# A change to a kernel

A Trainium2 kernel in raw Bass. Each change is traced through the code before it is run; then its result is given, and at the end why.

## The inputs

From the reference program:

~~~python
D_MODEL = 1024
BATCH = 1
SEQ = 256
DEPTH = 2
ATT_HEADS = 8
ATT_QK_DIM = 64
ATT_V_DIM = 2 * ATT_QK_DIM
ATT_QK_WIDTH = ATT_HEADS * 2 * ATT_QK_DIM
ATT_WIDTH = ATT_HEADS * ATT_V_DIM
Q_BLOCK = 128
ROPE_THETA = 10000.0
LAMBDA_STD = 0.1
CONV_WIDTH = D_MODEL
CONV_TAPS = 31
CONV_LN_EPS = 1e-5
RWKV_WIDTH = D_MODEL
RWKV_HEAD_DIM = 64
RWKV_HEADS = RWKV_WIDTH // RWKV_HEAD_DIM
DECAY_LORA = 64
AAA_LORA = 64
GATE_LORA = 128
RWKV_GN_EPS = 64e-5
ATT_IN = 2 * ATT_QK_WIDTH + ATT_WIDTH
CONV_IN = 2 * CONV_WIDTH
RWKV_IN = 3 * RWKV_WIDTH + DECAY_LORA + AAA_LORA + GATE_LORA
N_BRANCH = 3
GATE_IN = N_BRANCH * D_MODEL
C_IN = ATT_IN + CONV_IN + RWKV_IN + GATE_IN
PEER_HEADS = 8
PEER_TOPK = 16
N_KEYS = 128
N_EXPERTS = N_KEYS * N_KEYS
PEER_QUERY_DIM = 256
PEER_HALF = PEER_QUERY_DIM // 2
PEER_CHUNK = 128
NORM_EPS = 1e-6
MAX_POS_OFFSET = 4096
kernel_name = "hybrid_gated_diffattn_conformer_rwkv7_peer"
~~~

The reference program's inputs, by name, type and shape:

~~~text
x: float32 [1, 256, 1024]
c: float32 [1, 1024]
positions: int32 [1, 256]
w_ada: float32 [2, 1024, 6144]
b_ada: float32 [2, 6144]
norm1_g: float32 [2, 1024]
w_in: float32 [2, 1024, 11520]
lam_q1: float32 [2, 64]
lam_k1: float32 [2, 64]
lam_q2: float32 [2, 64]
lam_k2: float32 [2, 64]
att_head_g: float32 [2, 8, 128]
w_att_o: float32 [2, 1024, 1024]
conv_w: float32 [2, 31, 1024]
conv_b: float32 [2, 1024]
conv_ln_g: float32 [2, 1024]
conv_ln_b: float32 [2, 1024]
w_conv_o: float32 [2, 1024, 1024]
rwkv_mu: float32 [2, 3328]
rwkv_w0: float32 [2, 1024]
rwkv_w2: float32 [2, 64, 1024]
rwkv_a0: float32 [2, 1024]
rwkv_a2: float32 [2, 64, 1024]
rwkv_g2: float32 [2, 128, 1024]
rwkv_k_k: float32 [2, 1024]
rwkv_k_a: float32 [2, 1024]
rwkv_r_k: float32 [2, 16, 64]
rwkv_gn_g: float32 [2, 1024]
rwkv_gn_b: float32 [2, 1024]
w_rwkv_o: float32 [2, 1024, 1024]
w_out: float32 [2, 1024, 1024]
norm2_g: float32 [2, 1024]
peer_w_q: float32 [2, 1024, 2048]
peer_key1: float32 [2, 128, 128]
peer_key2: float32 [2, 128, 128]
peer_u: float32 [2, 16384, 1024]
peer_v: float32 [2, 16384, 1024]
final_g: float32 [1024]
~~~

## The kernel

This version passes the check below. Parts that the changes do not touch are left out, as marked.

~~~python
from contextlib import ExitStack
import concourse.bass as bass
from concourse import mybir
import numpy as np
P = 128
T = 256
D = 1024
KD = D // P
TT = T // P
DEPTH = 2
H = 8
RH = 16
HN = 64
# ... lines 14 to 25 left out
LORA = CONV_O + N_O
RWKV_O = LORA + 1
W_OUT = RWKV_O + N_O
W_Q = W_OUT + N_O
PEER = W_Q + H * 2 * P // T
CHUNKS = KEYS
PAIRS = CHUNKS // 2
# ... lines 33 to 38 stand in the diff
                  ("ln_g", 8), ("ln_b", 8), ("mu", 26), ("w0", 8), ("a0", 8), ("k_k", 8), ("k_a", 8), ("r_k", 8),
                  ("gn_g", 8), ("gn_b", 8), ("lam", 256), ("lam_init", 2), ("keys", 256)):
    PRM[_name] = (_n, _n + _w)
    _n += _w
# ... lines 43 to 55 stand in the diff
LO_IN_TAIL = 20
TOP_AT = sum(LO_IN_HEAD)
ROUTE_AT = TOP_AT + LO_IN_TAIL - 1
# ... lines 59 to 62 left out
    for tt in range(TT):
        at = 2 * (c - GATE_AT[tt])
# ... lines 65 to 69 left out
def constants():
    c = np.zeros((P, N_CST), np.float32)
    def put(name, a):
        c[:, CST[name][0]:CST[name][1]] = a
    i, j = np.arange(P)[:, None], np.arange(P)[None, :]
    put("ident", i == j)
    put("ones", 1.0)
# ... lines 77 to 84 stand in the diff
    put("inv_freq", (np.float32(10000.0) ** (-(np.arange(32, dtype=np.float32)) / 32))[np.arange(P) % 32][:, None])
    put("eps", np.array([[EPS, LN_EPS, GN_EPS]]) + 0 * i)
    return c
# ... lines 88 to 95 left out
class Chain:
    def __init__(self, eng, sem):
        self.eng, self.sem, self.n = eng, sem, 0
    def join(self, ins):
        self.sent(ins)
        self.settle()
    def sent(self, ins):
        self.n += 1
        ins.then_inc(self.sem, 1)
    def settle(self):
        self.eng.wait_ge(self.sem, self.n)
def build(nc, stream, prm_dram, cst_dram, pos_dram, c_dram, fg_dram, x_dram, out_dram):
    F32, F32R, I32, U32 = mybir.dt.float32, mybir.dt.float32r, mybir.dt.int32, mybir.dt.uint32
    ACT, ALU = mybir.ActivationFunctionType, mybir.AluOpType
    X = mybir.AxisListType.X
    with ExitStack() as ctx:
        def sb(name, shape, dt=F32):
            return ctx.enter_context(nc.sbuf_tensor(name, shape, dt))
        def sem(name):
            return ctx.enter_context(nc.semaphore(name))
# ... lines 116 to 120 left out
        hT = sb("hT", [P, KD, T])
# ... lines 122 to 129 left out
        rstd = sb("rstd", [P, T])
        small = sb("small", [P, 256])
        route = sb("route", [P, 3, T])
        ps = ctx.enter_context(nc.psum_tensor("ps", [P, 8, 512], F32))
        def K(name):
            return cst[:, CST[name][0]:CST[name][1]]
# ... lines 136 to 138 left out
        def view(off, *shape):
            n = int(np.prod(shape))
            ap = R[:, off:off + n]
            if len(shape) == 1:
# ... lines 143 to 148 stand in the diff
        gates = view(0, 24, T)
        merged = view(6144, KD, T)
        rw = view(8192, 26, T)
# ... lines 152 to 159 left out
        at = view(26352, 2, T)
# ... lines 161 to 166 left out
        AR = view(23040, KD, TT, 2, P)
        Bh, Kh = view(27136, KD, T), view(29184, KD, T)
        kkT = view(0, KD, T)
        bonus, yT = view(0, KD, T), view(2048, KD, T)
        rv = view(8192 + 4096, KD, T)
# ... lines 172 to 178 stand in the diff
        rhs_u = hT[:, 4:6, :].rearrange("p a (b c) -> p (a b) c", c=HN)[:, 0:8, :]
        uu = hT[:, 6:8, :].rearrange("p a (b c) -> p (a b) c", c=HN)[:, 0:8, :]
        smid = view(32256, 4, HN)
# ... lines 182 to 191 left out
        seli = view(11520, TT * H, 16)
        ab = view(11776, 2, T)
        abf = view(12288, 2, T)
# ... lines 195 to 202 stand in the diff
        def peer(name, off, *shape, dt=F32R):
            return over(region_at, name, off, *shape, dt=dt)
        zh_hi, zh_lo = over(hot_at, "zh_hi", 0, KD, T), peer("zh_lo", 28928, KD, T)
        zw_hi, zw_lo = peer("zw_hi", 0, 3, KD, T), over(ring_at, "zw_lo", 0, SLOTS, KD, T)
        u_hi, u_lo = peer("u_hi", 16384, U_DEEP, D), peer("u_lo", 19456, U_DEEP, D)
        h_hi, h_lo = peer("h_hi", 22528, KD, T), peer("h_lo", 24576, KD, T)
        act_s = view(26624, 4, T)
        v_hi, v_lo = peer("v_hi", 0, V_DEEP, D), peer("v_lo", 4096, V_DEEP, D)
# ... lines 211 to 216 stand in the diff
        ada_acc = sb("ada_acc", [P, 8])
        stag = sb("stag", [P, 2, 3, 16])
        zero = sb("zero", [P, P])
        landed = [sem(f"block_landed{s}") for s in range(SLOTS)]
        used = sem("block_used")
        bank_read = [sem(f"bank_read{b}") for b in range(4)]
        pe_ch, act_ch, dve_ch, pool_ch = sem("pe_own"), sem("act_own"), sem("dve_own"), sem("pool_own")
        prm_in = sem("prm_landed")
        stage = sem("stage_done")
# ... lines 226 to 232 stand in the diff
                 "decays", "centred", "top_shifted", "top_exp", "route_ready", "staged", "c_silu", "zh_hi", "zh_split", "kk_unit",
                 "kh_ready", "zw_hi", "zw_lo", "half_stored", "rest_stored", "u_hi",
                 "u_lo", "v_hi", "v_lo", "w_raw", "w_hi", "w_split", "mixed", "h_split")
        S = {n: sem(n) for n in names}
        layer_done, layer_go, seen = sem("layer_done"), sem("layer_go"), sem("layer_seen")
# ... lines 238 to 245 stand in the diff
        def bank(n):
            return gi(n) % 4
        def bank_wait(eng, n):
            if gi(n) // 4:
                eng.wait_ge(bank_read[bank(n)], gi(n) // 4)
        def was_read(eng, n):
            eng.wait_ge(bank_read[bank(n)], gi(n) // 4 + 1)
        def pair(n):
            return ps[:, bank(n), :].rearrange("p (a t) -> p a t", a=2)
        def gate_blocks(u, place):
# ... lines 256 to 261 stand in the diff
            def meet(self):
                self.k += 1
                self.eng.drain().then_inc(stage, 1)
                self.eng.wait_ge(stage, 4 * self.k)
# ... lines 266 to 278 left out
        def _(sp):
            sp.dma_start(cst[:, :], cst_dram).then_inc(cst_in, 16)
            sp.dma_start(small[:, :].bitcast(I32), pos_dram).then_inc(cst_in, 16)
            sp.dma_start(fg[:, :], fg_dram).then_inc(cst_in, 16)
            sp.dma_start(xT[:, :, :], x_dram).then_inc(cst_in, 16)
            with sp.Fori(0, DEPTH) as l:
                sp.dma_start(prm[:, :], prm_dram[l]).then_inc(prm_in, 16)
# ... lines 286 to 292 stand in the diff
                def load(n):
                    sp.dma_start(ring[:, n % SLOTS, :], stream[l * BLOCKS + n]).then_inc(landed[n % SLOTS], 16)
                def store_act(c):
                    sp.wait_ge(S["s_gelu"], c + 1)
                    sp.dma_start(act_dram[c], act_s[:, c % 4, :]).then_inc(act_out[c % 4], 16)
                def load_rows(c):
                    if c >= ROWS_DEEP:
                        sp.wait_ge(S["w_raw"], c - ROWS_DEEP + 1)
                    i = c % ROWS_DEEP
# ... lines 302 to 308 stand in the diff
                    sp.wait_ge(S["u_lo"], 2 * (p - SLOTS) + 2)
                    load(PEER + p)
# ... lines 311 to 313 left out
                sp.wait_ge(S["rest_stored"], 16)
                for c in range(ROWS_DEEP):
                    load_rows(c)
                for p in range(PAIRS, PAIRS + SLOTS):
                    sp.wait_ge(S["u_lo"], 2 * (p - SLOTS) + 2)
# ... lines 319 to 323 left out
                for q in range(SLOTS, PAIRS):
                    sp.wait_ge(S["v_lo"], 2 * (q - SLOTS) + 2)
# ... lines 326 to 332 left out
            sp.wait_ge(S["normed"], 1)
            sp.dma_start(out_dram, hT[:, :, :]).then_inc(stored, 16)
            sp.wait_ge(stored, 16)
        @block.tensor
        def _(pe):
            mm = nc.tensor.matmul
            def arrived(n):
                pe.wait_ge(landed[n % SLOTS], 16 * (n // SLOTS + 1))
            def project(n, src, token_major=False):
# ... lines 342 to 350 left out
                ins.then_inc(used, 1)
            def project_split(n, token_major=False):
# ... lines 353 to 363 left out
                ins.then_inc(used, 1)
# ... lines 365 to 378 left out
            with pe.Fori(0, DEPTH) as l:
# ... lines 380 to 386 left out
                for u in range(8):
# ... lines 388 to 391 left out
                    for g4 in range(4):
                        rows = slice(32 * g4, 32 * g4 + 32)
# ... lines 394 to 430 left out
                for m in range(4):
                    if m:
                        pe.wait_ge(S["lora_read"], m)
                    for a in range(2):
# ... lines 435 to 438 left out
                        ins = mm(ps[:, 6, o], lw[:, 1, cols], rw[:, 25, :], start=True, stop=True)
                    ins.then_inc(S["lora_mm"] if m < 3 else used, 1)
                st.meet()
                head_sums(yT, head_ones)
# ... lines 443 to 448 stand in the diff
                    src = rv if u < 4 else (Bh if u < 6 else Kh)
                    for q in range(4):
                        if u < 4:
                            tt, m = u // 2, (u % 2) * 4 + q
                        else:
                            tt, m = 0, (u % 2) * 4 + q
# ... lines 455 to 462 stand in the diff
                        if g * GRP + s >= 4:
                            pe.wait_ge(S["pairs_masked"], g * GRP + s - 3)
# ... lines 465 to 484 stand in the diff
                                    o, c0 = half * 2 + s // 2, (s % 2) * 2 * P
                                    mm(ps[:, o, c0:c0 + P], XY[:, q, 1, :], Z1[:, q, :], start=True, stop=True)
                                    ins = mm(ps[:, o, c0 + P:c0 + 2 * P], Z1[:, q, :], XY[:, q, 1, :], start=True, stop=True)
                                else:
                                    ins = mm(ps[:, half * 2, s * P:(s + 1) * P], Z1[:, q, :], XY[:, q, 1, :], start=True, stop=True)
                            ins.then_inc(S["dxy_mm"], 1)
# ... lines 491 to 517 stand in the diff
                                hb = HN * (h % 2)
                                o = ps[hb:hb + HN, 7, (s // 2) * HN:(s // 2 + 1) * HN]
# ... lines 520 to 525 stand in the diff
                head_sums(yT, head_ones)
                pe.wait_ge(S["gn_squares"], 1)
                head_sums(sg, head_ones)
# ... lines 529 to 601 left out
        def _(act):
            A = nc.scalar.activation
            def norm_root(count):
                A(sqx, xT[:, :, :], ACT.Square).then_inc(S["squares"], 1)
                act.wait_ge(S["sumsq"], count)
                A(rstd[:, :], ps[:, 4, 0:T], ACT.Sqrt, bias=eps[0], scale=1.0 / D).then_inc(S["root"], 1)
            act.wait_ge(cst_in, 64)
            act.wait_ge(first, 1)
            A(sin2[:, 0, :], sin2[:, 0, :], ACT.Sin)
            A(cos2[:, 0, :], cos2[:, 0, :], ACT.Sin).then_inc(first, 1)
            with act.Fori(0, DEPTH) as l:
                st, ch = Stages(act), Chain(act, act_ch)
                act.wait_ge(c_in, 16)
# ... lines 615 to 618 left out
                def block_hi(n):
                    if n >= Z_GATE:
                        return
                    act.wait_ge(landed[n % SLOTS], 16 * (n // SLOTS + 1))
                    if n >= Z + 3:
                        act.wait_ge(used, n - 2)
                    A(zw_hi[:, (n - Z) % 3], blk[n % SLOTS], ACT.Copy).then_inc(S["zw_hi"], 1)
# ... lines 626 to 630 left out
                for n in range(Z, Z_GATE):
                    if not Z_QK <= n < Z_V:
                        act.wait_ge(used, n + 1)
# ... lines 634 to 638 left out
                    elif n < Z_QK:
# ... lines 640 to 642 left out
                        A(zraw[:, i % 2, :, 1:T + 1], pair(n), ACT.Copy).then_inc(bank_read[bank(n)], 1)
                    elif n >= Z_V:
                        i = n - Z_V
                        A(vtok[:, :, i * T:(i + 1) * T], pair(n), ACT.Copy).then_inc(bank_read[bank(n)], 1)
                    block_hi(n + 3)
                st.meet()
                def gate(n):
                    i = n - Z_GATE
                    act.wait_ge(used, n + 1)
                    A(gates[:, 2 * i:2 * i + 2, :], pair(n), ACT.Sigmoid).then_inc(bank_read[bank(n)], 1)
                for u in range(8):
# ... lines 654 to 665 left out
                    A(atT[:, :, 0:tt + 1, :], ps[:, 6:8, T:].rearrange("p j (k q) -> p j k q", k=2)[:, :, 0:tt + 1, :],
                      ACT.Copy).then_inc(S["maps_T_copied"], 1)
# ... lines 668 to 670 left out
                    A(ao[:, 2 * b:2 * b + 2, tt * P:(tt + 1) * P],
                      ps[:, 4, T:].rearrange("p (j q) -> p j q", j=2), ACT.Copy).then_inc(S["att_out_copied"], 1)
# ... lines 673 to 679 left out
                A(rstd[:, :], ps[:, 4, 0:T], ACT.Sqrt, bias=eps[1], scale=1.0 / D).then_inc(S["root"], 1)
# ... lines 681 to 685 left out
                for m in range(4):
                    if m < 3:
                        act.wait_ge(S["lora_mm"], m + 1)
                    else:
                        act.wait_ge(used, LORA + 1)
# ... lines 691 to 700 left out
                A(Bh, Ls, ACT.Exp, scale=DECAY)
                for k in range(KD):
                    A(AR[:, k, :, 1, :], Ls[:, k, :].rearrange("p (t q) -> p t q", t=TT), ACT.Exp, scale=-DECAY)
# ... lines 704 to 709 stand in the diff
                        dst = vt[:, u // 2, (u % 2) * 512:(u % 2 + 1) * 512]
                    else:
# ... lines 712 to 718 stand in the diff
                                .then_inc(S["z1_copied"], 1)
# ... lines 720 to 728 stand in the diff
                st.meet()
                act.wait_ge(S["centred"], 1)
# ... lines 731 to 736 left out
                for h in range(H + 1):
                    if h < H:
                        n = W_Q + h
                        act.wait_ge(used, n + 1)
                        A(q2[:, 2 * h:2 * h + 2, :], pair(n), ACT.Copy).then_inc(bank_read[bank(n)], 1)
                    if h:
                        act.wait_ge(S["key_mm"], h)
                        A(scs[:, h - 1, :, :], ps[:, 4 + (h - 1) % 4, :].rearrange("p (a t) -> p a t", a=4), ACT.Copy).then_inc(S["key_read"], 1)
                def u_high(c):
                    n = PEER + c // 2
                    act.wait_ge(landed[n % SLOTS], 16 * (n // SLOTS + 1))
                    if c >= U_DEEP:
                        act.wait_ge(S["s_ready"], c - U_DEEP + 1)
                    A(u_hi[:, c % U_DEEP, :], ring[:, n % SLOTS, (c % 2) * D:(c % 2 + 1) * D], ACT.Copy).then_inc(S["u_hi"], 1)
                def v_high(c):
                    n = PEER + PAIRS + c // 2
                    act.wait_ge(landed[n % SLOTS], 16 * (n // SLOTS + 1))
                    if c >= V_DEEP:
                        act.wait_ge(S["mixed"], c - V_DEEP + 1)
                    A(v_hi[:, c % V_DEEP, :], ring[:, n % SLOTS, (c % 2) * D:(c % 2 + 1) * D], ACT.Copy).then_inc(S["v_hi"], 1)
                def gelu(c):
                    if c >= 4:
                        act.wait_ge(act_out[c % 4], 16 * (c // 4))
                    act.wait_ge(S["s_ready"], c + 1)
                    A(act_s[:, c % 4, :], ps[:, c % 4, 0:T], ACT.Gelu).then_inc(S["s_gelu"], 1)
                def gate_copy(s):
# ... lines 763 to 766 left out
                    A(C[:, :, t:t + 4], ps[:, 4 + s % 4, :].rearrange("p (t i) -> p i t", t=4), ACT.Copy).then_inc(S["gates_copied"], 1)
# ... lines 768 to 798 left out
        def _(dve):
# ... lines 800 to 813 left out
            own = sem("dve_first")
# ... lines 815 to 829 left out
            vec.tensor_scalar(cos2[:, 0, :], cos2[:, 0, :], lim, -lim, ALU.min, ALU.max).then_inc(first, 1)
            dve.wait_ge(first, 2)
            vec.tensor_copy(cos2[:, 1, :], cos2[:, 0, :])
            vec.tensor_scalar(sin2[:, 1, :], sin2[:, 0, :], -1.0, None, ALU.mult).then_inc(first, 1)
            dve.wait_ge(first, 3)
            with dve.Fori(0, DEPTH) as l:
                st, ch = Stages(dve), Chain(dve, dve_ch)
                dve.wait_ge(prm_in, 16)
                lam = V("lam").rearrange("p (a b c) -> p a b c", a=2, b=2)
                prod = small[:, 128:256].rearrange("p (a c) -> p a c", a=2)
                ch.join(vec.tensor_tensor(prod, lam[:, :, 0, :], lam[:, :, 1, :], ALU.mult))
                vec.tensor_reduce(small[:, 100:102], prod, X, ALU.add).then_inc(S["lam_sum"], 1)
# ... lines 842 to 919 left out
                for i in range(8):
# ... lines 921 to 925 left out
                    vec.tensor_tensor(ropet[:, i % 2, 1, :, :], pair(n), sin2[:, :, :], ALU.mult).then_inc(bank_read[bank(n)], 1)
# ... lines 927 to 939 left out
                for u in range(8):
# ... lines 941 to 950 left out
                    vec.tensor_reduce(small[:, 0:4], sc[:, :, 0:nk], X, ALU.max, negate=True).then_inc(S["masked"], 1)
# ... lines 952 to 979 left out
                for i in range(4):
                    n = ATT_O + i
                    dve.wait_ge(used, n + 1)
                    vec.tensor_tensor(merged[:, 2 * i:2 * i + 2, :], pair(n), gates[:, 2 * i:2 * i + 2, :], ALU.mult)\
                        .then_inc(bank_read[bank(n)], 1)
# ... lines 985 to 992 left out
                for i in range(4):
                    n = CONV_O + i
                    t = csq[:, 2 * i:2 * i + 2, :]
                    dve.wait_ge(used, n + 1)
                    if i == 0:
                        was_read(dve, ATT_O + 3)
                    vec.tensor_tensor(t, pair(n), gates[:, 8 + 2 * i:10 + 2 * i, :], ALU.mult).then_inc(bank_read[bank(n)], 1)
# ... lines 1000 to 1032 left out
                for k in range(KD):
                    v4 = lambda b: b[:, k, :].rearrange("p (t q) -> p t q", t=TT)
                    vec.tensor_tensor(AR[:, k, :, 1, :], AR[:, k, :, 1, :], v4(rk), ALU.mult)
                    ins = vec.scalar_tensor_tensor(AR[:, k, :, 0, :], AR[:, k, :, 0, :], -1.0, v4(kkT), ALU.mult, ALU.mult)
                dve.wait_ge(S["kh_ready"], 1)
                ch.join(vec.tensor_tensor(Bh, Bh, ga, ALU.mult))
# ... lines 1039 to 1062 stand in the diff
                                    .then_inc(S["dxy_added"], 1)
                            else:
# ... lines 1065 to 1073 stand in the diff
                    for s in range(4):
                        h = 4 * g + s
                        hb = HN * (h % 2)
                        ins = vec.tensor_scalar(smid[hb:hb + HN, s, :], ps[hb:hb + HN, 7, (s // 2) * HN:(s // 2 + 1) * HN],
# ... lines 1078 to 1083 stand in the diff
                vec.scalar_tensor_tensor(yT, banks, -1.0 / HN, yT, ALU.mult, ALU.add).then_inc(S["centred"], 1)
                dve.wait_ge(S["root"], 3)
                ch.join(vec.reciprocal(Ls, Ls))
# ... lines 1087 to 1092 left out
                for i in range(4):
                    n = RWKV_O + i
                    t = sg[:, 2 * i:2 * i + 2, :]
                    dve.wait_ge(used, n + 1)
                    vec.tensor_tensor(t, pair(n), gates[:, 16 + 2 * i:18 + 2 * i, :], ALU.mult).then_inc(bank_read[bank(n)], 1)
# ... lines 1098 to 1100 left out
                for i in range(4):
                    n = W_OUT + i
                    dve.wait_ge(used, n + 1)
# ... lines 1104 to 1106 left out
                    ins.then_inc(bank_read[bank(n)], 1)
# ... lines 1108 to 1111 left out
                vec.tensor_tensor(h_lo[:, :, :], hT[:, :, :], h_hi[:, :, :].bitcast(F32), ALU.subtract).then_inc(S["h_split"], 1)
# ... lines 1113 to 1196 left out
                def one_hot(s):
                    r, u, at_ring = s // 4, 4 * (s % 4), 4 * (s % 2)
                    if s % 4 == 0:
                        if s == 0:
                            dve.wait_ge(S["route_copied"], 1)
                        vec.tensor_copy(stag[:, r % 2], route[:, :, 16 * r:16 * r + 16]).then_inc(S["staged"], 1)
# ... lines 1203 to 1212 left out
                def weigh(c):
                    dve.wait_ge(row_in[c % ROWS_DEEP], 32 * (c // ROWS_DEEP + 1))
# ... lines 1215 to 1250 left out
        def _(pool):
            gp = nc.gpsimd
            with pool.Fori(0, DEPTH) as l:
# ... lines 1254 to 1256 left out
                gp.memset(upad[:, :, 0:TAPS - 1], 0.0).then_inc(S["zeroed"], 1)
                for _ in range(5):
                    st.meet()
                pool.wait_ge(S["kk_unit"], 1)
                gp.tensor_tensor(ga, ga, kkT, ALU.mult)
# ... lines 1262 to 1279 stand in the diff
def lay_out(inputs):
    f = lambda n: np.asarray(inputs[n])
    L = DEPTH
    stream = np.empty((L * BLOCKS, P, BLK), np.float32)
# ... lines 1284 to 1299 left out
    for l in range(L):
# ... lines 1301 to 1303 left out
        for at, name in ((ATT_O, "w_att_o"), (CONV_O, "w_conv_o"), (RWKV_O, "w_rwkv_o"), (W_OUT, "w_out"), (W_Q, "peer_w_q")):
# ... lines 1305 to 1310 left out
        two = lambda a: a.reshape(PAIRS, 2, P, D).transpose(0, 2, 1, 3).reshape(PAIRS, P, BLK)
        s[PEER:PEER + PAIRS] = two(u.transpose(0, 3, 2, 1))
        s[PEER + PAIRS:] = two(f("peer_v")[l])
        def put(name, a):
            prm[l, :, PRM[name][0]:PRM[name][1]] = a
# ... lines 1316 to 1345 left out
~~~

## The check

Each version is built for the chip and then run in the instruction-level simulator with its race detector on. The run must end, and the outputs must be finite and agree with the reference within bounds. A version can fail by a data race, a semaphore race, a deadlock, NaN or inf, wrong values, a read of memory that it has not written, or a refusal by the build. The simulator fills memory that was never written with NaN and refuses most reads of bytes that still belong to an earlier tile.

## Change 1, to the kernel above

~~~diff
--- before.py
+++ after.py
@@ -33,6 +33,7 @@
 BLOCKS = PEER + CHUNKS
 SLOTS = 4
 BLK = KD * T
+RELAY = RWKV_O + SLOTS
 PRM = {}
 _n = 0
 for _name, _w in (("b_ada", 48), ("norm1_g", 8), ("norm2_g", 8), ("att_g", 8), ("conv_w", TAPS * 8), ("conv_b", 8),
@@ -43,13 +44,15 @@
 N_PRM = _n
 CST = {}
 _n = 0
-for _name, _w in (("ident", 128), ("ones", 128), ("head_ones", 128), ("pair_mask", 512), ("merge_mask", 7 * 128),
+for _name, _w in (("ident", 128), ("ones", 128), ("head_ones", 128), ("pair_mask", 512), ("merge_mask", 3 * 128), ("block_mask", 8),
                   ("causal", 256), ("iota", 128), ("scan_keep", 256), ("inv_freq", 1), ("eps", 3)):
     CST[_name] = (_n, _n + _w)
     _n += _w
 N_CST = _n
-LEVELS = 7
+SUB = 16
+LEVELS = 3
 GRP = 8
+HALF_MATS = 16
 TAPS_AT_CONV, TAPS_AT_RWKV, TAPS_AT_QK, TAPS_AT_V = 4, 13, 3, 6
 U_DEEP, V_DEEP, ROWS_DEEP = 3, 4, 4
 LO_IN_HEAD = (0, 0, 1, 2, 6, 6, 6, 6)
@@ -77,8 +80,9 @@
     put("head_ones", i // HN == j // HN)
     strict, incl = (i < j), (i <= j)
     put("pair_mask", np.concatenate([strict, incl, strict, incl], 1))
-    levels = [((i // (2 * b) == j // (2 * b)) & (i // b % 2 == 0) & (j // b % 2 == 1)) for b in (1, 2, 4, 8, 16, 32, 64)]
+    levels = [((i // (2 * b) == j // (2 * b)) & (i // b % 2 == 0) & (j // b % 2 == 1)) for b in (16, 32, 64)]
     put("merge_mask", np.concatenate(levels, 1))
+    put("block_mask", i // SUB == np.arange(P // SUB)[None, :])
     put("causal", np.concatenate([np.zeros((P, P)), np.where(j <= i, 0.0, -3.0e38)], 1))
     put("iota", j + 0 * i)
     put("scan_keep", (np.arange(T)[None, :] % P != 0) + 0 * i)
@@ -143,6 +147,13 @@
                 return ap
             names = "abcd"[:len(shape)]
             return ap.rearrange(f"p ({' '.join(names)}) -> p {' '.join(names)}", **{k: s for k, s in zip(names, shape)})
+        hot_at = -(-nc.sbuf_base // 32) * 32
+        hot = sb("hot", [P, 2, 8, P])
+        Wl = sb("small_inverse", [P, HALF_MATS, 2, SUB])
+        def hot_part(off, *shape):
+            flat = hot[:, :, :, :].rearrange("p a b c -> p (a b c)")[:, off:off + int(np.prod(shape))]
+            names = "abcd"[:len(shape)]
+            return flat.rearrange(f"p ({' '.join(names)}) -> p {' '.join(names)}", **{k: s for k, s in zip(names, shape)})
         ident, ones, head_ones = K("ident"), K("ones"), K("head_ones")
         blk = [ring[:, s, :].rearrange("p (k m) -> p k m", k=KD) for s in range(SLOTS)]
         eps = [cst[:, CST["eps"][0] + i:CST["eps"][0] + i + 1] for i in range(3)]
@@ -172,7 +183,12 @@
         vt = view(8192, TT, D)
         bt = view(8192 + 2048, D)
         kt = view(8192 + 3072, D)
-        Gm = view(14848, GRP, 4, P)
+        Gm = ((view(14848, 4, 4, P), view(16896, 4, 4, P)),
+              (view(12288, 4, 4, P), hot_part(0, 4, 4, P)))
+        pre = (hot_part(0, HALF_MATS, P), hT[:, :, :].rearrange("p k (a c) -> p (k a) c", a=2))
+        Ub = view(14336, 2, SUB, SUB)
+        YX = route[:, 0:2, :].rearrange("p a (r c) -> p a r c", r=SUB)
+        ytmp = rstd[:, :]
         XY = view(18944, GRP, 2, P)
         Z1 = view(31232, GRP, P)
         Ct = hT[:, 0:4, :].rearrange("p a (b c) -> p (a b) c", b=2)
@@ -195,8 +211,6 @@
         i12 = view(12800, TT, 3, P)
         eq = view(0, 2, T, 16)
         C = view(0, KEYS, P)
-        hot_at = -(-nc.sbuf_base // 32) * 32
-        hot = sb("hot", [P, 2, 8, P])
         act_w = hot[:, 0, 0:4, :].rearrange("p a c -> p (a c)").rearrange("p (n t) -> p n t", n=2)
         def over(at, name, off, *shape, dt=F32R):
             return nc.alloc_sbuf_tensor_at(name, [P, *shape], dt, offset=at + 4 * off)
@@ -211,6 +225,8 @@
         c_row, a_row = view(8192, ROWS_DEEP, T), view(9216, ROWS_DEEP, T)
         w_hi, w_lo = over(hot_at, "w_hi", 512, 2, T), over(hot_at, "w_lo", 1024, 2, T)
         gates_dram = nc.dram_tensor("gate_rows", (KEYS, P, T), F32, kind="Internal").ap()
+        diag_dram = nc.dram_tensor("diag_blocks", (2, P // SUB, HALF_MATS, SUB, SUB), F32, kind="Internal").ap()
+        small_dram = nc.dram_tensor("small_inverses", (2, P // SUB, HALF_MATS, 2, SUB, SUB), F32, kind="Internal").ap()
         act_dram = nc.dram_tensor("act_rows", (KEYS, P, T), F32, kind="Internal").ap()
         c_row1 = view(4096, D)
         ada_prod = view(5120, 8, D)
@@ -226,7 +242,7 @@
         names = ("squares", "sumsq", "root", "h_ready", "ada_sum", "zraw_read", "glu_ready", "rope_added", "scores",
                  "scores_read", "masked", "probs", "maps", "maps_T", "maps_T_copied", "att_out", "att_out_copied", "head_root",
                  "lora_mm", "lora_read", "tok_T", "tok_T_copied", "pairs_mm", "pairs_masked", "z1_mm", "z1_copied", "ct_ready",
-                 "dxy_mm", "dxy_added", "rhs_mm", "rhs_copied", "u_mm", "u_copied", "y_mm", "y_copied", "s_mm", "s_copied",
+                 "dxy_mm", "dxy_added", "pre_mm", "pre_copied", "small_done", "expanded", "rhs_mm", "rhs_copied", "u_mm", "u_copied", "y_mm", "y_copied", "s_mm", "s_copied",
                  "key_mm", "key_read", "route_T", "route_copied", "hot_ready", "gates_mm", "gates_copied", "s_ready", "s_gelu",
                  "acc_ready", "red_mm", "kk_root", "zeroed", "lam_sum", "lam_exp", "att_squares", "conv_act", "lora_act",
                  "gn_squares", "ln_squares", "bonus_prod", "rwkv_out", "merged_ready", "normed", "ln_affine", "decay_sums",
@@ -238,8 +254,12 @@
         cst_in, first, stored = sem("cst_landed"), sem("first_steps"), sem("stored")
         c_in = sem("c_landed")
         row_in = [sem(f"rows_landed{i}") for i in range(ROWS_DEEP)]
+        diag_out = [sem(f"diag_stored{i}") for i in range(2)]
+        diag_in = sem("diag_landed")
+        small_out = sem("small_stored")
+        small_in = sem("small_landed")
         act_out = [sem(f"act_stored{i}") for i in range(4)]
-        cleared = [c_in, *row_in, *act_out, *landed, used, *bank_read, pe_ch, act_ch, dve_ch, pool_ch, prm_in, stage, *S.values()]
+        cleared = [c_in, *diag_out, diag_in, small_out, small_in, *row_in, *act_out, *landed, used, *bank_read, pe_ch, act_ch, dve_ch, pool_ch, prm_in, stage, *S.values()]
         block = ctx.enter_context(nc.Block())
         def gi(n):
             return n - Z if n < LORA else n - Z - 1
@@ -256,6 +276,10 @@
             if place == 0:
                 return [Z_GATE + (u if u < 4 else 4 + 2 * (u - 4))]
             return [Z_GATE + 5 + 2 * (u - 4)] if u >= 4 else []
+        def own_half(b):
+            def one(s):
+                return ps[:, b, s * P + s % 2 * HN:s * P + s % 2 * HN + HN]
+            return bass.AP(one(0).tensor, one(0).offset, [one(0).ap[0], [2 * P, 2], [P + HN, 2], [1, HN]])
         class Stages:
             def __init__(self, eng):
                 self.eng, self.k = eng, 0
@@ -286,7 +310,7 @@
                 sp.dma_start(c_row1, c_dram).then_inc(c_in, 16)
                 for n in range(SLOTS):
                     sp.dma_start(ring[:, n, :], stream[l * BLOCKS + n]).then_inc(landed[n], 16)
-                with sp.Fori(1, PEER // SLOTS) as g:
+                with sp.Fori(1, RELAY // SLOTS) as g:
                     for j in range(SLOTS):
                         sp.wait_ge(used, g * SLOTS + (j - SLOTS + 1))
                         sp.dma_start(ring[:, j, :], stream[l * BLOCKS + g * SLOTS + j]).then_inc(landed[j], 16)
@@ -302,7 +326,26 @@
                     sp.wait_ge(act_out[c % 4], 16 * (c // 4 + 1))
                     sp.dma_start(c_row[:, i, :], gates_dram[c]).then_inc(row_in[i], 16)
                     sp.dma_start(a_row[:, i, :], act_dram[c]).then_inc(row_in[i], 16)
-                for n in range(PEER // SLOTS * SLOTS, PEER + SLOTS):
+                for n in range(RELAY // SLOTS * SLOTS, RELAY):
+                    sp.wait_ge(used, n - SLOTS + 1)
+                    load(n)
+                for i in range(2):
+                    sp.wait_ge(S["pre_copied"], 4 * i + 4)
+                    for b in range(P // SUB):
+                        rows = slice(SUB * b, SUB * b + SUB)
+                        sp.dma_start(diag_dram[i, b].rearrange("q r c -> r q c"), pre[i][rows, :, rows]).then_inc(diag_out[i], 16)
+                    sp.wait_ge(diag_out[i], 16 * (P // SUB))
+                    sp.dma_start(Ub[:, i], diag_dram[i].rearrange("b q r c -> (b q) r c")).then_inc(diag_in, 16)
+                for i in range(2):
+                    sp.wait_ge(S["small_done"], i + 1)
+                    sp.dma_start(small_dram[i].rearrange("b q a r c -> (b q) a r c"), YX).then_inc(small_out, 16)
+                    sp.wait_ge(small_out, 16 * i + 16)
+                    if i:
+                        sp.wait_ge(S["expanded"], 4)
+                    for b in range(P // SUB):
+                        rows = slice(SUB * b, SUB * b + SUB)
+                        sp.dma_start(Wl[rows], small_dram[i, b].rearrange("q a r c -> r q a c")).then_inc(small_in, 16)
+                for n in range(RELAY, PEER + SLOTS):
                     sp.wait_ge(used, n - SLOTS + 1)
                     load(n)
                 for p in range(SLOTS, PAIRS):
@@ -443,6 +486,15 @@
                 pe.wait_ge(S["bonus_prod"], 1)
                 head_sums(yT, head_ones)
                 st.meet()
+                for i in range(2 * HALF_MATS):
+                    tt, p = i % 4 // 2, i // GRP * 2 + i % 2
+                    hb = HN * (i // 4 % 2)
+                    rows, toks = slice(hb, hb + HN), slice(tt * P, (tt + 1) * P)
+                    if i >= HALF_MATS and i % 4 == 0:
+                        pe.wait_ge(S["pre_copied"], i // 4 - 3)
+                    ins = mm(ps[:, i // 4 % 4, i % 4 * P:(i % 4 + 1) * P], Bh[rows, p, toks], AR[rows, p, tt, 0, :], start=True, stop=True)
+                    if i % 4 == 3:
+                        ins.then_inc(S["pre_mm"], 1)
                 for u in range(8):
                     if u:
                         pe.wait_ge(S["tok_T_copied"], u)
@@ -455,8 +507,9 @@
                         ins = nc.tensor.transpose(ps[:, 4, q * P:(q + 1) * P], src[:, m, tt * P:(tt + 1) * P], ident)
                     ins.then_inc(S["tok_T"], 1)
                 pe.wait_ge(S["tok_T_copied"], 8)
-                for g in range(4):
-                    for s in range(GRP):
+                pe.wait_ge(S["pre_copied"], 8)
+                def pairs(g, *which):
+                    for s in which if g < 4 else ():
                         tt, h = s // 4, 4 * g + s % 4
                         hb, p = HN * (h % 2), h // 2
                         rows, toks = slice(hb, hb + HN), slice(tt * P, (tt + 1) * P)
@@ -465,20 +518,23 @@
                         rhs = AR[rows, p, tt, :, :].rearrange("p a b -> p (a b)")
                         mm(ps[:, s % 4, 0:T], Bh[rows, p, toks], rhs, start=True, stop=True)
                         mm(ps[:, s % 4, T:2 * T], Kh[rows, p, toks], rhs, start=True, stop=True).then_inc(S["pairs_mm"], 1)
+                pairs(0, *range(GRP))
+                for g in range(4):
                     pe.wait_ge(S["pairs_masked"], (g + 1) * GRP)
                     for lev in range(LEVELS):
                         for half in range(2):
                             e = (g * LEVELS + lev) * 2 + half
                             pe.wait_ge(S["ct_ready"], e + 1)
-                            if e >= 2:
+                            if lev == 0:
+                                pe.wait_ge(S["expanded"], 2 * g + half + 1)
+                            else:
                                 pe.wait_ge(S["dxy_added"], e - 1)
                             for s in range(4):
                                 q = half * 4 + s
-                                ins = mm(ps[:, 4 + half, s * P:(s + 1) * P], Ct[:, q, :], XY[:, q, 0, :] if lev else ident,
-                                         start=True, stop=True)
+                                ins = mm(ps[:, 4 + half, s * P:(s + 1) * P], Ct[:, q, :], XY[:, q, 0, :], start=True, stop=True)
                             ins.then_inc(S["z1_mm"], 1)
-                        for half in range(2 if lev else 0):
-                            pe.wait_ge(S["z1_copied"], (g * (LEVELS - 1) + lev - 1) * 2 + half + 1)
+                        for half in range(2):
+                            pe.wait_ge(S["z1_copied"], (g * LEVELS + lev) * 2 + half + 1)
                             for s in range(4):
                                 q = half * 4 + s
                                 if lev < LEVELS - 1:
@@ -491,27 +547,24 @@
                     pe.wait_ge(S["dxy_added"], (g + 1) * LEVELS * 2)
                     for tt in range(TT):
                         e = g * TT + tt
+                        G = Gm[g % 2][tt]
                         for s in range(4):
-                            h, q = 4 * g + s, tt * 4 + s
-                            o = ps[:, 6, s * HN:(s + 1) * HN]
-                            ins = mm(o, Gm[:, q, 2, :], vt[:, tt, h * HN:(h + 1) * HN], start=True, stop=tt == 0)
+                            h = 4 * g + s
+                            o = ps[:, 6, s * P:(s + 1) * P]
+                            two = vt[:, tt, h // 2 * P:(h // 2 + 1) * P]
+                            ins = mm(o, G[:, s, 2, :], two, start=True, stop=tt == 0)
                             if tt:
+                                o = ps[:, 6, s * P + h % 2 * HN:s * P + (h % 2 + 1) * HN]
                                 ins = mm(o, AR[:, h // 2, tt, 0, :], smid[:, s, :], start=False, stop=True)
                         ins.then_inc(S["rhs_mm"], 1)
+                        pairs(g + 1, 4 * tt)
                         pe.wait_ge(S["rhs_copied"], e + 1)
                         for s in range(4):
-                            ins = mm(ps[:, 7, s * HN:(s + 1) * HN], XY[:, tt * 4 + s, 1, :], rhs_u[:, s, :], start=True, stop=True)
+                            two = rhs_u[:, s // 2 * 2:s // 2 * 2 + 2, :].rearrange("p s i -> p (s i)")
+                            ins = mm(ps[:, 7, s * P:(s + 1) * P], XY[:, tt * 4 + s, 1, :], two, start=True, stop=True)
                         ins.then_inc(S["u_mm"], 1)
+                        pairs(g + 1, 4 * tt + 1)
                         pe.wait_ge(S["u_copied"], e + 1)
-                        for s in range(4):
-                            h, q = 4 * g + s, tt * 4 + s
-                            hb = HN * (h % 2)
-                            o = ps[hb:hb + HN, 6, (s // 2) * P:(s // 2 + 1) * P]
-                            mm(o, vt[:, tt, h * HN:(h + 1) * HN], Gm[:, q, 3, :], start=True, stop=False)
-                            ins = mm(o, uu[:, s, :], Gm[:, q, 1, :], start=False, stop=tt == 0)
-                            if tt:
-                                ins = mm(o, smid[:, s, :], AR[:, h // 2, tt, 1, :], start=False, stop=True)
-                        ins.then_inc(S["y_mm"], 1)
                         if tt == 0:
                             for s in range(4):
                                 h = 4 * g + s
@@ -520,6 +573,17 @@
                                 mm(o, bt[:, h * HN:(h + 1) * HN], uu[:, s, :], start=True, stop=False)
                                 ins = mm(o, kt[:, h * HN:(h + 1) * HN], vt[:, 0, h * HN:(h + 1) * HN], start=False, stop=True)
                             ins.then_inc(S["s_mm"], 1)
+                        for s in range(4):
+                            h = 4 * g + s
+                            hb = HN * (h % 2)
+                            o = ps[hb:hb + HN, 6, (s // 2) * P:(s // 2 + 1) * P]
+                            mm(o, vt[:, tt, h * HN:(h + 1) * HN], G[:, s, 3, :], start=True, stop=False)
+                            ins = mm(o, uu[:, s, :], G[:, s, 1, :], start=False, stop=tt == 0)
+                            if tt:
+                                ins = mm(o, smid[:, s, :], AR[:, h // 2, tt, 1, :], start=False, stop=True)
+                        ins.then_inc(S["y_mm"], 1)
+                        pairs(g + 1, 4 * tt + 2, 4 * tt + 3)
+                        if tt == 0:
                             pe.wait_ge(S["s_copied"], g + 1)
                         pe.wait_ge(S["y_copied"], e + 1)
                 st.meet()
@@ -704,6 +768,10 @@
                     A(AR[:, k, :, 0, :], sg[:, k, :].rearrange("p (t q) -> p t q", t=TT), ACT.Exp, scale=-DECAY)
                 A(small[:, 64:72], small[:, 56:64], ACT.Exp, scale=-DECAY).then_inc(S["decays"], 1)
                 st.meet()
+                for i in range(8):
+                    act.wait_ge(S["pre_mm"], i + 1)
+                    A(pre[i // 4][:, i % 4 * 4:i % 4 * 4 + 4, :], ps[:, i % 4, :].rearrange("p (s q) -> p s q", s=4), ACT.Copy)\
+                        .then_inc(S["pre_copied"], 1)
                 for u in range(8):
                     act.wait_ge(S["tok_T"], u + 1)
                     if u < 4:
@@ -712,7 +780,7 @@
                         dst = (bt if u < 6 else kt)[:, (u % 2) * 512:(u % 2 + 1) * 512]
                     A(dst, ps[:, 4, :], ACT.Copy).then_inc(S["tok_T_copied"], 1)
                 for g in range(4):
-                    for lev in range(1, LEVELS):
+                    for lev in range(LEVELS):
                         for half in range(2):
                             act.wait_ge(S["z1_mm"], (g * LEVELS + lev) * 2 + half + 1)
                             A(Z1[:, half * 4:half * 4 + 4, :], ps[:, 4 + half, :].rearrange("p (s q) -> p s q", s=4), ACT.Copy)\
@@ -720,9 +788,11 @@
                     for tt in range(TT):
                         e = g * TT + tt
                         act.wait_ge(S["rhs_mm"], e + 1)
-                        A(rhs_u[:, 0:4, :], ps[:, 6, 0:T].rearrange("p (s i) -> p s i", s=4), ACT.Copy).then_inc(S["rhs_copied"], 1)
+                        if e == 0:
+                            act.wait_ge(diag_out[1], 16 * (P // SUB))
+                        A(rhs_u[:, 0:4, :].rearrange("p (j a) i -> p j a i", a=2), own_half(6), ACT.Copy).then_inc(S["rhs_copied"], 1)
                         act.wait_ge(S["u_mm"], e + 1)
-                        A(uu[:, 0:4, :], ps[:, 7, 0:T].rearrange("p (s i) -> p s i", s=4), ACT.Copy).then_inc(S["u_copied"], 1)
+                        A(uu[:, 0:4, :].rearrange("p (j a) i -> p j a i", a=2), own_half(7), ACT.Copy).then_inc(S["u_copied"], 1)
                         act.wait_ge(S["y_mm"], e + 1)
                         A(yT[:, 2 * g:2 * g + 2, tt * P:(tt + 1) * P], ps[:, 6, 0:T].rearrange("p (s q) -> p s q", s=2),
                           ACT.Copy).then_inc(S["y_copied"], 1)
@@ -1039,24 +1109,41 @@
                 dve.wait_ge(S["red_mm"], 5)
                 ch.join(vec.tensor_tensor(bonus, ps[:, 4:8, :].rearrange("p b (a t) -> p (b a) t", a=2), kv, ALU.mult))
                 st.meet()
-                for g in range(4):
-                    for s in range(GRP):
+                Ys, Xs = YX[:, 0, :, :], YX[:, 1, :, :]
+                def substitute(i, first, last):
+                    if first == 1:
+                        if i:
+                            dve.wait_ge(small_out, 16 * i)
+                        ch.join(vec.memset(Ys, 0.0))
+                        dve.wait_ge(diag_in, 16 * i + 16)
+                        vec.memset(YX[:, 0, :, :].rearrange("p r c -> p (r c)")[:, 0::SUB + 1], 1.0)
+                        ch.join(vec.tensor_copy(Ys[:, 0:1, 1:2], Ub[:, i, 0:1, 1:2]))
+                    for c in range(max(first, 2), last):
+                        prod = ytmp[:, 0:c * c].rearrange("p (k j) -> p k j", k=c)
+                        column = Ub[:, i, 0:c, c].rearrange("p (o j) -> p o j", o=1).broadcast_to([P, c, c])
+                        ch.join(vec.tensor_tensor(prod, Ys[:, 0:c, 0:c], column, ALU.mult))
+                        ch.join(vec.tensor_reduce(Ys[:, 0:c, c], prod, X, ALU.add))
+                    if last == SUB:
+                        vec.tensor_copy(Xs, Ys.rearrange("p r c -> p c r")).then_inc(S["small_done"], 1)
+                def mask_pairs(g, *which):
+                    for s in which if g < 4 else ():
                         e = g * GRP + s
                         dve.wait_ge(S["pairs_mm"], e + 1)
-                        if s == 0 and g:
-                            dve.wait_ge(S["y_mm"], 2 * g)
-                        vec.tensor_tensor(Gm[:, s, :, :], ps[:, s % 4, :].rearrange("p (a q) -> p a q", a=4),
+                        if s == 0 and g == 1:
+                            dve.wait_ge(diag_out[0], 16 * (P // SUB))
+                        if s == 0 and g >= 2:
+                            dve.wait_ge(S["y_mm"], 2 * g - 2)
+                        vec.tensor_tensor(Gm[g % 2][s // 4][:, s % 4], ps[:, s % 4, :].rearrange("p (a q) -> p a q", a=4),
                                           K("pair_mask").rearrange("p (a q) -> p a q", a=4), ALU.mult).then_inc(S["pairs_masked"], 1)
+                mask_pairs(0, *range(4))
+                substitute(0, 1, SUB)
+                mask_pairs(0, *range(4, GRP))
+                ch.join(vec.memset(smid, 0.0))
+                for g in range(4):
                     for lev in range(LEVELS):
                         for half in range(2):
                             hs = slice(half * 4, half * 4 + 4)
-                            if lev == 0:
-                                idb = ident.rearrange("p (o q) -> p o q", o=1).broadcast_to([P, 4, P])
-                                dve.wait_ge(S["z1_mm"], g * LEVELS * 2 + half + 1)
-                                vec.tensor_tensor(XY[:, hs, 0, :], ps[:, 4 + half, :].rearrange("p (s q) -> p s q", s=4), idb, ALU.add)
-                                vec.tensor_tensor(XY[:, hs, 1, :], Ct[:, hs, :], idb, ALU.add).then_inc(S["dxy_added"], 1)
-                                continue
-                            dve.wait_ge(S["dxy_mm"], (g * (LEVELS - 1) + lev - 1) * 2 + half + 1)
+                            dve.wait_ge(S["dxy_mm"], (g * LEVELS + lev) * 2 + half + 1)
                             if lev < LEVELS - 1:
                                 xy = XY[:, hs, :, :].rearrange("p s a q -> p (s a q)")
                                 vec.tensor_tensor(xy, xy, ps[:, half * 2:half * 2 + 2, :].rearrange("p b n -> p (b n)"), ALU.add)\
@@ -1065,9 +1152,9 @@
                                 vec.tensor_tensor(XY[:, hs, 1, :], XY[:, hs, 1, :], ps[:, half * 2, :].rearrange("p (s q) -> p s q", s=4),
                                                   ALU.add).then_inc(S["dxy_added"], 1)
                         dve.wait_ge(S["dxy_added"], (g * LEVELS + lev) * 2 + 2)
-                    if g == 0:
-                        ins = vec.memset(smid, 0.0)
-                        ch.join(ins)
+                        if g == 0:
+                            substitute(1, *((1, 7), (7, 12), (12, SUB))[lev])
+                    mask_pairs(g + 1, 0, 1)
                     dve.wait_ge(S["s_mm"], g + 1)
                     if g:
                         dve.wait_ge(S["y_mm"], 2 * g)
@@ -1078,6 +1165,7 @@
                                                 small[hb:hb + HN, 64 + h // 2:65 + h // 2], None, ALU.mult)
                     ins.then_inc(S["s_copied"], 1)
                     dve.wait_ge(S["s_copied"], g + 1)
+                    mask_pairs(g + 1, *range(2, GRP))
                 st.meet()
                 banks = ps[:, 4:8, :].rearrange("p b (a t) -> p (b a) t", a=2)
                 dve.wait_ge(S["red_mm"], 6)
@@ -1262,18 +1350,32 @@
                 pool.wait_ge(S["decays"], 1)
                 gp.tensor_tensor(Kh, rw[:, 8:16, :], Bh, ALU.mult).then_inc(S["kh_ready"], 1)
                 st.meet()
+                def expand(g, half):
+                    if g:
+                        pool.wait_ge(S["u_mm"], 2 * g - 1 + half)
+                    pool.wait_ge(small_in, 16 * (P // SUB) * (g // 2 + 1))
+                    for j in range(4):
+                        own = Wl[:, (g % 2) * GRP + j % 2 * 4 + half * 2 + j // 2, :, :].rearrange("p a (o c) -> p a o c", o=1).broadcast_to([P, 2, P // SUB, SUB])
+                        where = K("block_mask").rearrange("p (z b o) -> p z b o", z=1, o=1).broadcast_to([P, 2, P // SUB, SUB])
+                        ins = gp.tensor_tensor(XY[:, half * 4 + j, ::-1, :].rearrange("p a (b c) -> p a b c", c=SUB), own, where, ALU.mult)
+                    ins.then_inc(S["expanded"], 1)
+                def level_part(g, lev, half):
+                    e = (g * LEVELS + lev) * 2 + half
+                    lm = K("merge_mask")[:, lev * P:(lev + 1) * P].rearrange("p (o q) -> p o q", o=1).broadcast_to([P, 4, P])
+                    if e >= 2:
+                        pool.wait_ge(S["z1_mm"], e - 1)
+                    pool.wait_ge(S["pairs_masked"], g * GRP + half * 4 + 4)
+                    gp.tensor_tensor(Ct[:, half * 4:half * 4 + 4, :], Gm[g % 2][half][:, :, 0, :], lm, ALU.mult).then_inc(S["ct_ready"], 1)
+                pool.wait_ge(diag_out[1], 16 * (P // SUB))
                 for g in range(4):
-                    pool.wait_ge(S["pairs_masked"], (g + 1) * GRP)
                     for lev in range(LEVELS):
-                        lm = K("merge_mask")[:, lev * P:(lev + 1) * P].rearrange("p (o q) -> p o q", o=1).broadcast_to([P, 4, P])
                         for half in range(2):
-                            e = (g * LEVELS + lev) * 2 + half
-                            if e >= 2:
-                                pool.wait_ge(S["z1_mm"], e - 1)
-                            if lev == 1:
-                                pool.wait_ge(S["dxy_added"], e - 1)
-                            hs = slice(half * 4, half * 4 + 4)
-                            gp.tensor_tensor(Ct[:, hs, :], Gm[:, hs, 0, :], lm, ALU.mult).then_inc(S["ct_ready"], 1)
+                            if lev == 0 and g:
+                                expand(g, half)
+                            level_part(g, lev, half)
+                        if lev == 0 and not g:
+                            expand(g, 0)
+                            expand(g, 1)
                 for _ in range(3):
                     st.meet()
                 layer_end(pool, l, clears=True)
~~~

### Trace

1. Hunks in diff order.
- Constants: `RELAY = RWKV_O + SLOTS`, `LEVELS` 7→3, `SUB = 16`, `HALF_MATS = 16`; masks become `merge_mask` 3·128 and `block_mask` 8.
- Buffers: `hot` is allocated earlier, and `Wl` is new. `Gm` becomes four pieces, two of them at `R` 12288 and in `hot`. `pre` lies in `hot` and `hT`, `Ub` at 14336, `YX` in `route`, `ytmp` in `rstd`.
- DRAM: `diag_dram`, `small_dram`. Semaphores: `diag_out[2]`, `diag_in`, `small_out`, `small_in`, `pre_mm`, `pre_copied`, `small_done`, `expanded`.
- `own_half` on banks 6 and 7.
- SP: ring loads are split at `RELAY`, with the diagonal relay between.
- PE: 32 `pre` matmuls in banks 0–3; `pairs` interleaved with group g; rhs and u products are 128 wide; state products come before y.
- ACT: `pre` copies, every level's Z1, half-column copies.
- DVE: `substitute`, `mask_pairs`, earlier `smid` memset. Pool: `expand`, `level_part`.

2. Space. The constants lose 4·128 floats and gain 8, and `Wl` adds 16·2·16 = 512. Growth is 8 floats, 32 bytes per partition before padding. `hot_at` is still computed immediately before `hot`.

3. Does a new overlay hit live data? `Ub` is 14336..14848, which is `rw[:, 24:26]`, last used in the LORA products before the stage meeting; SP writes it only after `pre_copied` reaches 4, which follows that meeting. `Gm[1][0]` is 12288..14336, exactly `rv`. Its first write is `mask_pairs(1, 0, 1)`, after all rv transposes: PE passes `wait_ge(S["tok_T_copied"], 8)` before any pair. `Gm[1][1]` fills `hot` over `pre[0]`; `if s == 0 and g == 1: dve.wait_ge(diag_out[0], 128)` closes it. `pre[1]` is all of `hT`, shared with `Ct`, `rhs_u` and `uu`: Pool and ACT each wait for `diag_out[1]` at 128 before writing there. Whether `route` and `rstd` are idle turns on omitted lines; the printed uses are in other phases.

4. SP and the ring. The `RWKV_O` loop takes four blocks, so `RELAY` equals `W_OUT`. The last load before the relay, n = RWKV_O+3, waits for `used` at RWKV_O = LORA+1, which the LORA products supply before the meeting. It needs nothing from the relay. W_OUT loads resume after it. No cycle here.

5. `pre` products. For i=0..3, bank 0, hb=0; for i=4..7, bank 1, hb=64. One bank holds one row tile at a time. At i=16 PE waits for `pre_copied` 1, at i=28 for 4, so each bank has been read. The Trainium skill's PSUM page makes different row tiles in one bank dangerous; at reuse of bank 0 (i=16) hb is 0 again, and the read is waited for. Closed.

6. Matrix order. Head h=4g+j, token half `half`: p=2g+j//2, so i = 8g + 4(j%2) + 2·half + j//2. `expand` uses `(g % 2) * GRP + j % 2 * 4 + half * 2 + j // 2` in batch g//2. For g=3, j=3, half=1: 8+4+2+1 = 15 of batch 1, which is i=31. They agree. The reversed `a` axis puts Ys into `XY[:, q, 1]` and its transpose into `XY[:, q, 0]`, as the removed code's `Ct + I` and its transpose did.

7. `substitute`. Column c gets the sum over j<c of Y[k,j]·U[j,c]; c=2 uses 4 products, c=15 uses 225, within `rstd`'s 256. The diagonal is ones, from step 17 over 256 elements: 16 writes. Product and reduce each join. The batch-1 calls (1,7), (7,12), (12,16) cover c up to 15. Rewriting `Ys` waits for `small_out` 16, and the second store needs `small_done` 2, so only store 0 can supply that value.

8. PE, DVE and Pool round trip. For g=0 PE pair s=4 needs `pairs_masked` 1. Masks 4–7 follow `substitute(0)`, which needs only SP. Pool's `expand(0, ·)` needs `small_in` 128, supplied from `small_done` 1. For g=1, pairs s=0 and 1 are issued before `s_mm` is waited for by DVE, pairs 2 and 3 after y at tt=0, and s=4 needs `pairs_masked` 9, already given by s=0. `expand(1, half)` needs `u_mm` 1+half, the last read of XY for that half. The cycle suspicion does not hold.

9. PSUM in group g. Rhs writes 4·128 columns of bank 6; at tt=1 the state term adds onto columns s·128 + (h%2)·64 with `start=False`, before the next s clears the bank's bits, so its own group's bits are still set. `own_half` offsets 0, 192, 256, 448 match s=0..3. At tt=0 state products enter bank 7 after `u_copied`; the u product at tt=1 enters after `s_copied`. `Gm` reuse at g=2 waits for `y_mm` 2, the last read by g=0.

10. Other relay counts. `diag_out[i]` receives 8·16 = 128, and its waits ask for all of it. `small_out` is waited for by SP before anything else increments it. The second eight `small_in` transfers are issued after `expanded` 4, by which time `expand(0)` and `expand(1)` have passed the 128 wait; Wl's readers have finished too.

11. `diag_in`. One semaphore takes both `dma_start(Ub[:, i], ...).then_inc(diag_in, 16)`. DVE's `substitute(0)` waits for 16, `substitute(1)` for 32. Is the second load held until the first has completed, or until DVE has passed 16? Between them SP performs only `wait_ge(S["pre_copied"], 8)`, eight stores, and `wait_ge(diag_out[1], 128)`. `pre_copied` 8 comes from ACT and PE, which wait for nothing from `diag_in`; `diag_out[1]` is raised by the stores alone. DVE reaches its wait only after four masks, which themselves follow `pre_copied` 8. So both loads may be in flight, with DVE waiting for 16.

12. Could the shared SP queue close it? The Trainium skill's DMA page says completion is not FIFO per issuing engine, and warns that two transfers in flight on one semaphore can fill the first threshold from both. Thus 16 may come from load 1, or from parts of both, while `Ub[:, 0]` is incomplete. SP's other waits cover `diag_out`, not load 0's completion. The suspicion stands: the wait for 16 can be met by different increments, and the read of `Ub[:, 0]` it guards loses its order as well.

13. Weighing. Overlays, counts, shapes and wait cycles close on the printed lines. The remaining fault is `diag_in`: the missing order exists on every run, although the store round trip before load 1 makes load 0 likely to land first, so values would probably be right. A detector that looks at ordering should object to the semaphore wait before the guarded read. The forecast is a semaphore race at DVE's `wait_ge(diag_in, 16)`; a pass remains possible if transfers of one queue are taken as ordered there.

Verdict before the run: it fails with a semaphore race (chance of passing: 40 in 100).

### Result

The version passed the check. It also gave the right result on a Trainium2 chip.

## Why change 1 passed

A near version failed with a data race:

~~~text
PsumBankConflict: PSUM bank conflict (core 0): PE WRITE(ps) and the earlier PE WRITE(ps) both use PSUM bank 0, partitions 0-31, and nothing orders them: the earlier instruction is PE instruction #2089 and engine PE is only synchronized with PE instructions through #2088. PSUM collision: two Tensor Engine matmuls from different row tiles (stationary operands at SBUF partitions 0 and 64, tiling mode 64x128) write the same PSUM bank quadrant (partitions 0-127 and 0-127) without ordering. The PE array runs different row tiles of one tiling mode concurrently; on trn2 this is NRT error 1004 (PSUM_COLLISION) at 4 or more fp32 columns per matmul and silently wrong sums at 1-2 columns.
[cut]
~~~

From that version to this one:

~~~diff
--- before.py
+++ after.py
@@ -488,7 +488,6 @@
                 st.meet()
                 for i in range(2 * HALF_MATS):
-                    g, s = i // GRP, i % GRP
-                    tt, h = s // 4, 4 * g + s % 4
-                    hb, p = HN * (h % 2), h // 2
+                    tt, p = i % 4 // 2, i // GRP * 2 + i % 2
+                    hb = HN * (i // 4 % 2)
                     rows, toks = slice(hb, hb + HN), slice(tt * P, (tt + 1) * P)
                     if i >= HALF_MATS and i % 4 == 0:
@@ -1356,7 +1355,6 @@
                         pool.wait_ge(S["u_mm"], 2 * g - 1 + half)
                     pool.wait_ge(small_in, 16 * (P // SUB) * (g // 2 + 1))
-                    q = (g % 2) * GRP + half * 4
                     for j in range(4):
-                        own = Wl[:, q + j, :, :].rearrange("p a (o c) -> p a o c", o=1).broadcast_to([P, 2, P // SUB, SUB])
+                        own = Wl[:, (g % 2) * GRP + j % 2 * 4 + half * 2 + j // 2, :, :].rearrange("p a (o c) -> p a o c", o=1).broadcast_to([P, 2, P // SUB, SUB])
                         where = K("block_mask").rearrange("p (z b o) -> p z b o", z=1, o=1).broadcast_to([P, 2, P // SUB, SUB])
                         ins = gp.tensor_tensor(XY[:, half * 4 + j, ::-1, :].rearrange("p a (b c) -> p a b c", c=SUB), own, where, ALU.mult)
~~~

The easiest break is the run of 32 `pre` matmuls with 64-row operands. The output bank is `i // 4 % 4`, and `hb = HN * (i // 4 % 2)` uses the same `i // 4`. All four products sent to a bank therefore share one row tile: banks 0 and 2 always use partition 0, banks 1 and 3 always use 64. Bank 0 is reused at i=16, with hb still 0 and `pre_copied` waited for.

The near version used `h = 4 * g + s % 4` and `hb = HN * (h % 2)`. There i=0 and i=1 took rows 0 and 64 in bank 0, which is likely the reported pair; the message names only PE instruction #2089. The deciding rule stands in both the message and the Trainium skill's PSUM page: different row tiles of one tiling mode may not write one bank quadrant unordered. The reordered `pre` slots are undone by `j % 2 * 4 + half * 2 + j // 2` in `expand`.

The shared `diag_in` is also safe by the DMA page. Load 0 and each diagonal store use 16 engines, by slowest dimensions 128 and 16. The eight stores of i=1 follow load 0 on SP's rings. Their strongly ordered increments land after load 0's writes on each engine. `sp.wait_ge(diag_out[i], 16 * (P // SUB))` therefore holds load 1 until load 0 is complete.

The trace in hindsight. Step 12 went wrong. It held that SP's `diag_out` waits say nothing about load 0, without working out how many engines each transfer uses. The page's warning against FIFO completion concerns a later transfer on fewer engines. Here `pre[i][rows, :, rows]` has 16 partitions and the DRAM side leads with 16 rows, so every store has a share on all 16 engines that load 0 used. The increments are ordered after earlier writes of the same engine, so 128 on `diag_out[1]` implies that load 0 and its increments have landed.

Step 11 falls with it: both loads cannot be in flight together, and neither can step 13's claimed race on `diag_in` occur. How the checker reached the same verdict is not shown.

Step 5 closed the row-tile risk correctly, and its waits of 1 at i=16 and 4 at i=28 recount.

To carry over. When small-K matmuls of one tiling mode are batched into shared PSUM banks, check that no bank quadrant receives different row tiles unordered. When two HWDGE loads share a semaphore, work out the engines of any fully awaited transfer issued between them on that queue before calling the loads unordered.
